# Reordering of the VectorE step in global attention, and interleaving of the up and down products and residual updates in the feed-forward

A Trainium2 kernel in raw Bass, reviewed for correctness before it was run.

## The reference

~~~python
import jax, jax.numpy as jnp
from jax import lax
import numpy as np
D_MODEL = 1024
BATCH = 1
SEQ = 1024
DEPTH = 2
GRID_W = 64
CTX_LEN = 256
HEAD_DIM = 64
NA_HEADS = 4
GA_HEADS = 8
GA_KV_HEADS = 2
WA_HEADS = 4
WA_KV_HEADS = 2
D_MIX = (NA_HEADS + GA_HEADS + WA_HEADS) * HEAD_DIM
NA_WIN_ROWS = 8
NA_WIN_COLS = 16
WA_RADIUS = 128
Q_BLOCK = 128
D_FF = 2816
CONV_W = 3
ROPE_THETA = 10000.0
ROPE_PAIRS_PER_AXIS = HEAD_DIM // 4
EPS = 1e-6
N_MOD = 6
PROJ_SIZES = (NA_HEADS * HEAD_DIM, NA_HEADS * HEAD_DIM, NA_HEADS * HEAD_DIM,
              GA_HEADS * HEAD_DIM, GA_KV_HEADS * HEAD_DIM, GA_KV_HEADS * HEAD_DIM,
              WA_HEADS * HEAD_DIM, WA_KV_HEADS * HEAD_DIM, WA_KV_HEADS * HEAD_DIM)
PROJ_SPLITS = tuple(int(s) for s in np.cumsum(PROJ_SIZES)[:-1])
D_PROJ = int(sum(PROJ_SIZES))
kernel_name = "hymba_style_parallel_heads_dit_block"
def rmsnorm(x, g):
    xf = x.astype(jnp.float32)
    y = xf * lax.rsqrt(jnp.mean(xf * xf, axis=-1, keepdims=True) + EPS)
    return (y * g.astype(jnp.float32)).astype(x.dtype)
def modulate(h, shift, scale):
    return h * (1 + scale) + shift
def axial_rope(n_tokens):
    t = jnp.arange(n_tokens, dtype=jnp.int32)
    row = (t // GRID_W).astype(jnp.float32)
    col = (t % GRID_W).astype(jnp.float32)
    inv = ROPE_THETA ** (-jnp.arange(ROPE_PAIRS_PER_AXIS, dtype=jnp.float32) / ROPE_PAIRS_PER_AXIS)
    ang = jnp.concatenate([row[:, None] * inv, col[:, None] * inv], axis=-1)
    return jnp.cos(ang), jnp.sin(ang)
def apply_rope(x, cos, sin):
    xf = x.astype(jnp.float32)
    half = HEAD_DIM // 2
    x1, x2 = xf[..., :half], xf[..., half:]
    c = cos[None, :, None, :]
    s = sin[None, :, None, :]
    return jnp.concatenate([x1 * c - x2 * s, x1 * s + x2 * c], axis=-1).astype(x.dtype)
def dense_attn(q, k, v, sink=None):
    B, Lq, H, d = q.shape
    KVH = k.shape[2]
    G = H // KVH
    qg = q.reshape(B, Lq, KVH, G, d)
    s = jnp.einsum('bqkgd,bskd->bkgqs', qg, k).astype(jnp.float32) * (d ** -0.5)
    if sink is not None:
        sk = jnp.broadcast_to(sink.reshape(KVH, G)[None, :, :, None, None].astype(jnp.float32),
                              s.shape[:-1] + (1,))
        p = jax.nn.softmax(jnp.concatenate([s, sk], axis=-1), axis=-1)[..., :-1]
    else:
        p = jax.nn.softmax(s, axis=-1)
    o = jnp.einsum('bkgqs,bskd->bqkgd', p.astype(v.dtype), v)
    return o.reshape(B, Lq, H, d)
def neighbourhood_attn(q, k, v, kc, vc, rpb):
    B, S, H, d = q.shape
    rows = S // GRID_W
    kr = min(NA_WIN_ROWS, rows)
    kw = NA_WIN_COLS
    qg = q.reshape(B, rows, GRID_W, H, d)
    kg = k.reshape(B, rows, GRID_W, H, d)
    vg = v.reshape(B, rows, GRID_W, H, d)
    col = jnp.arange(GRID_W)
    col_idx = jnp.clip(col - kw // 2, 0, GRID_W - kw)[:, None] + jnp.arange(kw)[None]
    dc = col_idx - col[:, None]
    row = jnp.arange(rows)
    row_start = jnp.clip(row - kr // 2, 0, rows - kr)
    scale = d ** -0.5
    def one_row(args):
        r, rs, q_r = args
        k_nb = lax.dynamic_slice_in_dim(kg, rs, kr, axis=1)[:, :, col_idx]
        v_nb = lax.dynamic_slice_in_dim(vg, rs, kr, axis=1)[:, :, col_idx]
        dr = rs + jnp.arange(kr) - r
        bias = rpb[:, dr[:, None, None] + NA_WIN_ROWS - 1, dc[None] + NA_WIN_COLS - 1]
        bias = bias.transpose(0, 2, 1, 3).astype(jnp.float32)
        s_loc = jnp.einsum('bwhd,brwchd->bhwrc', q_r, k_nb).astype(jnp.float32) * scale + bias[None]
        s_loc = s_loc.reshape(B, H, GRID_W, kr * kw)
        s_ctx = jnp.einsum('bwhd,bchd->bhwc', q_r, kc).astype(jnp.float32) * scale
        p = jax.nn.softmax(jnp.concatenate([s_loc, s_ctx], axis=-1), axis=-1).astype(v.dtype)
        p_loc = p[..., :kr * kw].reshape(B, H, GRID_W, kr, kw)
        p_ctx = p[..., kr * kw:]
        return (jnp.einsum('bhwrc,brwchd->bwhd', p_loc, v_nb)
                + jnp.einsum('bhwc,bchd->bwhd', p_ctx, vc))
    o = lax.map(one_row, (row, row_start, qg.swapaxes(0, 1)))
    return o.swapaxes(0, 1).reshape(B, S, H, d)
def global_gqa(q, k, v, kc, vc):
    B, S, H, d = q.shape
    k_all = jnp.concatenate([k, kc], axis=1)
    v_all = jnp.concatenate([v, vc], axis=1)
    nb = S // Q_BLOCK
    qb = q.reshape(B, nb, Q_BLOCK, H, d).swapaxes(0, 1)
    o = lax.map(lambda qi: dense_attn(qi, k_all, v_all), qb)
    return o.swapaxes(0, 1).reshape(B, S, H, d)
def window_gqa(q, k, v, kc, vc, sink):
    B, S, H, d = q.shape
    KVH = k.shape[2]
    G = H // KVH
    nb = S // Q_BLOCK
    span = Q_BLOCK + 2 * WA_RADIUS
    pad = ((0, 0), (WA_RADIUS, WA_RADIUS), (0, 0), (0, 0))
    kp = jnp.pad(k, pad)
    vp = jnp.pad(v, pad)
    idx = (jnp.arange(nb) * Q_BLOCK)[:, None] + jnp.arange(span)[None]
    kb = kp[:, idx]
    vb = vp[:, idx]
    kpos = idx - WA_RADIUS
    qpos = jnp.arange(S).reshape(nb, Q_BLOCK)
    valid = ((jnp.abs(qpos[:, :, None] - kpos[:, None, :]) <= WA_RADIUS)
             & (kpos[:, None, :] >= 0) & (kpos[:, None, :] < S))
    qb = q.reshape(B, nb, Q_BLOCK, KVH, G, d)
    scale = d ** -0.5
    s_loc = jnp.einsum('bnqkgd,bnskd->bnkgqs', qb, kb).astype(jnp.float32) * scale
    s_loc = jnp.where(valid[None, :, None, None], s_loc, -jnp.inf)
    s_ctx = jnp.einsum('bnqkgd,bckd->bnkgqc', qb, kc).astype(jnp.float32) * scale
    s_sink = jnp.broadcast_to(sink.reshape(KVH, G)[None, None, :, :, None, None].astype(jnp.float32),
                              s_loc.shape[:-1] + (1,))
    p = jax.nn.softmax(jnp.concatenate([s_loc, s_ctx, s_sink], axis=-1), axis=-1).astype(v.dtype)
    L = kc.shape[1]
    o = (jnp.einsum('bnkgqs,bnskd->bnqkgd', p[..., :span], vb)
         + jnp.einsum('bnkgqc,bckd->bnqkgd', p[..., span:span + L], vc))
    return o.reshape(B, S, H, d)
def token_mix(h, hc, w_in, q_gain, k_gain, rpb, sink, w_out, cos, sin, with_ctx_out):
    B, S, _ = h.shape
    L = hc.shape[1]
    heads = lambda t: t.reshape(t.shape[:-1] + (-1, HEAD_DIM))
    qa, ka, va, qb, kb, vb, qw, kw, vw = [heads(t) for t in jnp.split(h @ w_in, PROJ_SPLITS, axis=-1)]
    qca, kca, vca, qcb, kcb, vcb, qcw, kcw, vcw = [heads(t) for t in jnp.split(hc @ w_in, PROJ_SPLITS, axis=-1)]
    qb = apply_rope(rmsnorm(qb, q_gain), cos, sin)
    kb = apply_rope(rmsnorm(kb, k_gain), cos, sin)
    kcb = rmsnorm(kcb, k_gain)
    qw = apply_rope(qw, cos, sin)
    kw = apply_rope(kw, cos, sin)
    oa = neighbourhood_attn(qa, ka, va, kca, vca, rpb)
    ob = global_gqa(qb, kb, vb, kcb, vcb)
    ow = window_gqa(qw, kw, vw, kcw, vcw, sink)
    out = jnp.concatenate([oa, ob, ow], axis=2).reshape(B, S, D_MIX) @ w_out
    if not with_ctx_out:
        return out, None
    oca = dense_attn(qca, kca, vca)
    ocb = dense_attn(rmsnorm(qcb, q_gain), kcb, vcb)
    ocw = dense_attn(qcw, kcw, vcw, sink)
    out_c = jnp.concatenate([oca, ocb, ocw], axis=2).reshape(B, L, D_MIX) @ w_out
    return out, out_c
def conv_ffn(h, w_up, conv_w, conv_b, w_down):
    a, b = jnp.split(h @ w_up, 2, axis=-1)
    n = a.shape[1]
    half = CONV_W // 2
    ap = jnp.pad(a, ((0, 0), (half, half), (0, 0)))
    a = sum(ap[:, j:j + n] * conv_w[j] for j in range(CONV_W)) + conv_b
    return (jax.nn.silu(a) * b) @ w_down
def setup_inputs(seed: int = 0) -> dict:
    key = jax.random.key(seed)
    ks = jax.random.split(key, 20)
    f32 = jnp.float32
    nrm = lambda k, shape, s: jax.random.normal(k, shape, f32) * s
    D = D_MODEL
    return {
        "x": nrm(ks[0], (BATCH, SEQ, D), 1.0),
        "c": nrm(ks[1], (BATCH, D), 1.0),
        "ctx": nrm(ks[2], (BATCH, CTX_LEN, D), 1.0),
        "c_ctx": nrm(ks[3], (D,), 1.0),
        "attn_norm": 1.0 + nrm(ks[4], (DEPTH, D), 0.05),
        "ffn_norm": 1.0 + nrm(ks[5], (DEPTH, D), 0.05),
        "w_mod": nrm(ks[6], (DEPTH, D, N_MOD * D), 0.5 * D ** -0.5),
        "b_mod": nrm(ks[7], (DEPTH, N_MOD * D), 0.02),
        "w_in": nrm(ks[8], (DEPTH, D, D_PROJ), D ** -0.5),
        "q_gain": 1.0 + nrm(ks[9], (DEPTH, HEAD_DIM), 0.05),
        "k_gain": 1.0 + nrm(ks[10], (DEPTH, HEAD_DIM), 0.05),
        "na_rpb": nrm(ks[11], (DEPTH, NA_HEADS, 2 * NA_WIN_ROWS - 1, 2 * NA_WIN_COLS - 1), 0.1),
        "wa_sink": nrm(ks[12], (DEPTH, WA_HEADS), 0.5),
        "w_out": nrm(ks[13], (DEPTH, D_MIX, D), D_MIX ** -0.5),
        "w_up": nrm(ks[14], (DEPTH, D, 2 * D_FF), D ** -0.5),
        "conv_w": nrm(ks[15], (DEPTH, CONV_W, D_FF), CONV_W ** -0.5),
        "conv_b": nrm(ks[16], (DEPTH, D_FF), 0.01),
        "w_down": nrm(ks[17], (DEPTH, D_FF, D), D_FF ** -0.5),
        "final_norm": 1.0 + nrm(ks[18], (D,), 0.05),
    }
def reference(x, c, ctx, c_ctx, attn_norm, ffn_norm, w_mod, b_mod, w_in, q_gain, k_gain,
              na_rpb, wa_sink, w_out, w_up, conv_w, conv_b, w_down, final_norm):
    S = x.shape[1]
    cos, sin = axial_rope(S)
    c_act = jax.nn.silu(c)
    cc_act = jax.nn.silu(c_ctx)
    cx = ctx
    for l in range(DEPTH):
        last = l == DEPTH - 1
        mx = (c_act @ w_mod[l] + b_mod[l])[:, None, :]
        mc = cc_act @ w_mod[l] + b_mod[l]
        sh_a, sc_a, gt_a, sh_f, sc_f, gt_f = jnp.split(mx, N_MOD, axis=-1)
        csh_a, csc_a, cgt_a, csh_f, csc_f, cgt_f = jnp.split(mc, N_MOD, axis=-1)
        h = modulate(rmsnorm(x, attn_norm[l]), sh_a, sc_a)
        hc = modulate(rmsnorm(cx, attn_norm[l]), csh_a, csc_a)
        o, oc = token_mix(h, hc, w_in[l], q_gain[l], k_gain[l], na_rpb[l], wa_sink[l], w_out[l],
                          cos, sin, not last)
        x = x + gt_a * o
        x = x + gt_f * conv_ffn(modulate(rmsnorm(x, ffn_norm[l]), sh_f, sc_f),
                                w_up[l], conv_w[l], conv_b[l], w_down[l])
        if not last:
            cx = cx + cgt_a * oc
            cx = cx + cgt_f * conv_ffn(modulate(rmsnorm(cx, ffn_norm[l]), csh_f, csc_f),
                                       w_up[l], conv_w[l], conv_b[l], w_down[l])
    return rmsnorm(x, final_norm)
_drawn_inputs = setup_inputs
def setup_inputs(seed=0):
    import zlib
    import numpy as np
    out = dict(_drawn_inputs(seed))
    spreads = {}
    factors = {'attn_norm': 8.0,
     'q_gain': 8.0,
     'k_gain': 8.0,
     'na_rpb': 8.0,
     'wa_sink': 8.0,
     'conv_b': 8.0}
    for name, (base, spread) in spreads.items():
        noise = np.random.default_rng([zlib.crc32(name.encode()), seed]).standard_normal(out[name].shape)
        drawn = base * np.exp(spread * noise) if base else spread * noise
        out[name] = __import__('jax').numpy.asarray(drawn.astype(out[name].dtype))
    for name, factor in factors.items():
        out[name] = (out[name] * factor).astype(out[name].dtype)
    return out
~~~

## The kernel before

This version passed the check below.

Parts that the change does not touch are left out, as marked.

~~~python
from contextlib import ExitStack
import concourse.bass as bass
import numpy as np
from concourse import mybir
F32 = mybir.dt.float32
F32R = mybir.dt.float32r
ALU = mybir.AluOpType
ACT = mybir.ActivationFunctionType
AX = mybir.AxisListType
P = 128
D = 1024
KT = D // P
SEQ, CTX = 1024, 256
TOK = SEQ + CTX
DEPTH = 2
GRID_W = 64
HD = 64
NA_ROWS, NA_COLS = 8, 16
F = 2816
FT = F // P
N_MOD = 6
EPS = 1e-6
MASKED = -1.0e38
QSCALE = HD ** -0.5
CHUNKS = [(0, 512), (512, 512), (1024, 256)]
NQ = SEQ // P
NB = TOK // P
BT = 2 * NA_ROWS - 1
BC = 2 * NA_COLS - 1
BIW = 9
NA_Q, NA_K, NA_V = 0, 256, 512
GA_Q, GA_K, GA_V = 768, 1280, 1408
WA_Q, WA_K, WA_V = 1536, 1792, 1920
V_TILES = [(NA_V, NA_V + 64), (NA_V + 128, NA_V + 192), (GA_V, GA_V + 64), (WA_V, WA_V + 64)]
QK_TILES = ([(NA_Q + 128 * i, NA_Q + 128 * i + 64) for i in range(2)]
# ... lines 36 to 39 left out
QK_NA_Q, QK_NA_K, QK_GA_Q, QK_GA_K, QK_WA_K, QK_WA_Q = 0, 2, 4, 8, 9, 10
O_NA, O_GA, O_WA = 0, 2, 6
O_ROWS = ([(128 * i, 128 * i + 64) for i in range(2)]
          + [(256 + 64 * i, 256 + 64 * (i + 4)) for i in range(4)]
          + [(768 + 64 * i, 768 + 64 * (i + 2)) for i in range(2)])
CONSTS = {}
# ... lines 46 to 51 left out
N_CONST = _at
# ... lines 53 to 86 left out
def program(nc, a):
    ctx = ExitStack()
    with ctx:
        KB = 1024
# ... lines 91 to 107 left out
        def sem(name):
            s = phases[-1].stack.enter_context(nc.semaphore(name))
            phases[-1].sems.append(s)
            return s
        ps = ctx.enter_context(nc.psum_tensor("ps", [P, 8, 512], F32))
        BIG, RING, XAT, QKAT, FIX = 0, 80 * KB, 104 * KB, 144 * KB, 204 * KB
# ... lines 114 to 184 left out
        x_spill = nc.dram_tensor("x_spill", [P, KT, TOK], F32)
        def load():
# ... lines 187 to 192 left out
            NCH = DEPTH * 12
# ... lines 194 to 297 left out
        def norm(l, w, toks, spill=False, final=False):
# ... lines 299 to 304 left out
            with nc.Block() as blk:
# ... lines 306 to 350 left out
                def _(dve):
# ... lines 352 to 363 left out
                    for c, (t0, n) in enumerate(chunks):
                        dve.wait_ge(s_sqrt, c + 1)
                        dve.reciprocal(rstd[:, t0:t0 + n], rstd[:, t0:t0 + n]).then_inc(s_rs, 1)
                    dve.wait_ge(s_rs, len(chunks))
                    if final:
                        for k in range(KT):
# ... lines 370 to 380 left out
                    for k in range(KT + 1):
# ... lines 382 to 389 left out
                        if k >= 1:
                            kk = k - 1
                            for i, (t0, n, v) in enumerate(segs):
                                dve.wait_ge(s_hi, ns * kk + i + 1)
                                dve.scalar_tensor_tensor(out=h_lo[:, kk, t0:t0 + n], in0=nt[:, kk % 2, t0:t0 + n],
                                                         scalar=modv[:, l * 48 + 3 * w * KT + kk, v:v + 1],
                                                         in1=h_hi[:, kk, t0:t0 + n].bitcast(F32),
                                                         op0=ALU.add, op1=ALU.subtract).then_inc(s_lo, 1)
        def three_pass(pe, out, wh, wl, mh, ml):
            n = len(wh)
            for p_, (w_, m_) in enumerate(((wh, mh), (wh, ml), (wl, mh))):
# ... lines 401 to 403 left out
        class Tiles:
# ... lines 405 to 408 left out
            def split_hi(self, act, i, s, first=False):
                act.wait_ge(self.raw[s], 32 * i + 32)
                if not first:
                    act.wait_ge(self.mm, self.n * (2 * i + s - 1))
                act.activation(w_hi[:, s], w_raw[:, s], ACT.Copy).then_inc(self.hi, 1)
            def split_lo(self, dve, i, s):
                dve.wait_ge(self.hi, 2 * i + s + 1)
# ... lines 416 to 426 left out
        def project_in(l):
# ... lines 428 to 434 left out
            NG = len(cols) // 2
# ... lines 436 to 569 left out
        NA, GA, WA = "na", "ga", "wa"
# ... lines 571 to 582 left out
        def attention(l, kind, q_tiles):
# ... lines 584 to 591 left out
            U = 2 * q_tiles
# ... lines 593 to 624 left out
            def ot_after(u):
                return (u - 2) // 2 if u % 2 == 0 and u >= 2 else None
            def pt_runs(u, bl):
                ws = [blocks[u][b][1] for b in bl]
                out, k0 = [], 0
# ... lines 630 to 635 left out
            with nc.Block() as blk:
# ... lines 637 to 646 left out
                def _(act):
# ... lines 648 to 662 left out
                    def exp(i, u):
                        act.wait_ge(s_mx, i * U + u + 1)
                        if u >= 2:
                            act.wait_ge(s_tr, i * g_at[U] + g_at[u - 1])
                            act.wait_ge(s_ri, i * U + u - 1)
                        if kind == GA:
# ... lines 669 to 672 left out
                        else:
                            if kind == WA:
                                act.activation(col(s1, u), col(skc, u), ACT.Exp, bias=col(nmx, u)).then_inc(s_ex, 1)
                            act.activation(prob[:, u % 2, 0:total[u]], prob[:, u % 2, 0:total[u]], ACT.Exp,
                                           bias=col(nmx, u), accum_out=col(s0, u)).then_inc(s_ex, 1)
                    def pt_part(i, u):
                        for g, bl in enumerate(groups[u]):
                            act.wait_ge(s_tr, i * g_at[U] + g_at[u] + g + 1)
                            if g == 0 and u >= 1:
                                act.wait_ge(s_pv, i * U + u)
# ... lines 683 to 711 left out
                def _(pe):
                    def qk_product(i, u):
# ... lines 714 to 726 left out
                        m.then_inc(s_qk, 1)
                    def transposes(i, u, gs):
                        for g in gs:
                            if g == 0:
                                pe.wait_ge(s_ex, i * ex_at[U] + ex_at[u + 1])
                            n_ = g_at[u] + g
                            if n_ >= 2:
                                pe.wait_ge(s_pl, i * g_at[U] + n_ - 1)
                            for k, b in reversed(list(enumerate(groups[u][g]))):
                                c, w_, _ = blocks[u][b]
# ... lines 737 to 739 left out
                    def value_product(i, u):
                        h0 = HD * (u % 2)
                        pe.wait_ge(s_pl, i * g_at[U] + g_at[u + 1])
                        if u >= 1:
                            pe.wait_ge(s_oe, i * U + u)
# ... lines 745 to 790 left out
                def _(dve):
# ... lines 792 to 808 left out
                    def q_part(i, t):
                        dve.wait_ge(s_qh, i * q_tiles + t + 1)
                        dve.scalar_tensor_tensor(out=q_lo[:, t % 2:t % 2 + 1, :],
                                                 in0=qk[:, bass.ds(q0 + i, 1), t * P:(t + 1) * P], scalar=QSCALE,
                                                 in1=q_hi[:, t % 2:t % 2 + 1, :].bitcast(F32), op0=ALU.mult,
                                                 op1=ALU.subtract).then_inc(s_ql, 1)
                    def maximum(i, u):
                        dve.wait_ge(s_qk, i * U + u + 1)
                        m0 = i * mp_at[U] + mp_at[u]
                        if u >= 2:
                            dve.wait_ge(s_ex, i * ex_at[U] + ex_at[u - 1])
                        if kind == GA:
                            n = min(total[u], 1024)
                            dve.tensor_reduce(col(part, u), scores(u, 0, n), AX.X, ALU.max).then_inc(s_mp, 1)
                            if total[u] > 1024:
                                dve.tensor_reduce(col(mx, u), scores(u, 1024, total[u] - 1024), AX.X, ALU.max)\
                                    .then_inc(s_mp, 1)
                                dve.wait_ge(s_mp, m0 + 2)
                                dve.tensor_scalar(col(nmx, u), col(part, u), col(mx, u), -1.0, ALU.max, ALU.mult)\
                                    .then_inc(s_mx, 1)
                            else:
                                dve.wait_ge(s_mp, m0 + 1)
                                dve.tensor_scalar(col(nmx, u), col(part, u), -1.0, None, ALU.mult).then_inc(s_mx, 1)
                            return
                        lo, n, bias = span[u]
                        if u >= 2:
                            dve.wait_ge(s_tr, i * g_at[U] + g_at[u - 1])
                        dve.memset(tick, 0.0)
                        init = MASKED if kind == NA else col(skc, u)
# ... lines 838 to 844 left out
                        dve.tensor_tensor_reduce(prob[:, u % 2, n:n + CTX], scores(u, n, CTX), zeros[:, :], 1.0,
                                                 init, ALU.add, ALU.max, col(mx, u)).then_inc(s_mp, 1)
                        dve.wait_ge(s_mp, m0 + n_mp[u])
                        if n:
                            dve.tensor_scalar(col(nmx, u), col(part, u), col(mx, u), -1.0, ALU.max, ALU.mult)\
                                .then_inc(s_mx, 1)
                        else:
                            dve.tensor_scalar(col(nmx, u), col(mx, u), -1.0, None, ALU.mult).then_inc(s_mx, 1)
                    def pt_part(i, u):
                        for g, bl in enumerate(groups[u]):
                            n_ = g_at[u] + g
                            dve.wait_ge(s_ph, i * g_at[U] + n_ + 1)
                            for k0, k1, rows in pt_runs(u, bl):
                                m = dve.tensor_tensor(pt_lo[0:rows, bl[0] + k0:bl[0] + k1, :],
# ... lines 859 to 907 left out
                    with dve.Fori(0, pairs) as i:
# ... lines 909 to 930 left out
                        for u in range(U):
# ... lines 932 to 938 left out
                            if u + 2 < U:
                                maximum(i, u + 2)
                            if u + 1 < U:
                                inverse(i, u + 1)
# ... lines 943 to 945 left out
        def global_attention(l, q_tiles):
# ... lines 947 to 953 left out
            for gi, ts in enumerate(qgroups):
                group_first.append(len(units))
                for s in range(2):
                    batches.append((ts, s))
                    for pos, t in enumerate(ts):
                        units.append((gi, t, s, pos, len(batches) - 1))
            U, NBT, NG_ = len(units), len(batches), len(qgroups)
            k_first = [0 if t < NQ else SEQ for _, t, _, _, _ in units]
            n_bl = [(TOK - k) // P for k in k_first]
            groups = [[range(j, min(j + 4, n)) for j in range(0, n, 4)] for n in n_bl]
            g_at = [sum(len(groups[v]) for v in range(u)) for u in range(U + 1)]
            n_mp = [2 if n > 8 else 1 for n in n_bl]
            mp_at = [sum(n_mp[:u]) for u in range(U + 1)]
# ... lines 967 to 980 left out
            with nc.Block() as blk:
# ... lines 982 to 988 left out
                def _(act):
                    def q_part(i, gi):
                        if gi >= 2:
                            act.wait_ge(s_qk, i * U + group_first[gi - 1])
                        t0, n = qgroups[gi][0] * P, len(qgroups[gi]) * P
                        act.activation(gq_hi[:, gi % 2:gi % 2 + 1, 0:n], qk[:, bass.ds(QK_GA_Q + i, 1), t0:t0 + n],
                                       ACT.Copy, scale=QSCALE).then_inc(s_qh, 1)
                    def exp(i, u):
                        act.wait_ge(s_mx, i * U + u + 1)
                        if u >= 2:
                            act.wait_ge(s_tr, i * g_at[U] + g_at[u - 1])
                        for c, n in parts(u):
                            act.activation(prob[:, u % 2, c:c + n], scores(u, c, n), ACT.Exp, bias=col(nmx, u))\
                                .then_inc(s_ex, 1)
                    def pt_part(i, u):
                        _, _, _, pos, bt = units[u]
                        for g, bl in enumerate(groups[u]):
                            n_ = g_at[u] + g
                            if g == 0 and pos == 0 and bt >= 1:
                                act.wait_ge(s_pv, i * NBT + bt)
                            act.wait_ge(s_tr, i * g_at[U] + n_ + 1)
                            act.activation(gp_hi[:, bl[0]:bl[-1] + 1, pos * P:(pos + 1) * P],
                                           ps[:, 5 + n_ % 2, 0:len(bl) * P].rearrange("p (b c) -> p b c", c=P),
                                           ACT.Copy).then_inc(s_ph, 1)
                    def out_part(i, bt):
                        ts, s = batches[bt]
                        h, n, t0 = slice(HD * s, HD * s + HD), len(ts) * P, ts[0] * P
                        act.wait_ge(s_of, i * NBT + bt + 1)
                        act.activation(o_hi[h, bass.ds(O_GA + i, 1), t0:t0 + n],
# ... lines 1018 to 1023 left out
                    with act.Fori(0, pairs) as i:
                        q_part(i, 0)
                        exp(i, 0)
                        for u in range(U):
                            if u + 1 < U:
                                exp(i, u + 1)
                            pt_part(i, u)
                            gi = units[u][0]
                            if u == group_first[gi] and gi + 1 < NG_:
                                q_part(i, gi + 1)
                            if u - 1 in ends:
# ... lines 1035 to 1038 left out
                def _(pe):
                    def qk_product(i, u):
# ... lines 1041 to 1045 left out
                        for c in range(0, n_bl[u] * P, 512):
                            n = min(512, n_bl[u] * P - c)
                            if c >= 1024 and u >= 1:
                                pe.wait_ge(s_ex, i * mp_at[U] + mp_at[u])
                            k0 = k_first[u] + c
                            m = three_pass(pe, scores(u, c, n), [gq_hi[h, gi % 2, pos * P:(pos + 1) * P]],
                                           [gq_lo[h, gi % 2, pos * P:(pos + 1) * P]], [k_hi[h, k0:k0 + n]],
                                           [k_lo[h, k0:k0 + n]])
                        m.then_inc(s_qk, 1)
                    def transposes(i, u, gs):
                        for g in gs:
                            if g == 0:
                                pe.wait_ge(s_ex, i * mp_at[U] + mp_at[u + 1])
                            n_ = g_at[u] + g
                            if n_ >= 2:
                                pe.wait_ge(s_pl, i * g_at[U] + n_ - 1)
                            for k, b in enumerate(groups[u][g]):
                                m = pe.transpose(ps[:, 5 + n_ % 2, k * P:(k + 1) * P],
                                                 prob[:, u % 2, b * P:(b + 1) * P], ident[:, :])
                            m.then_inc(s_tr, 1)
                    def value_product(i, u):
                        bt = units[u][4]
                        ts, s = batches[bt]
                        n, kt = len(ts) * P, k_first[u] // P
                        pe.wait_ge(s_pl, i * g_at[U] + g_at[u + 1])
                        if bt >= 1:
                            pe.wait_ge(s_of, i * NBT + bt)
                        three_pass(pe, ps[:, 7, 0:n], [gv_hi[:, s, kt + b, :] for b in range(n_bl[u])],
                                   [gv_lo[:, s, kt + b, :] for b in range(n_bl[u])],
                                   [gp_hi[:, b, 0:n] for b in range(n_bl[u])],
# ... lines 1076 to 1078 left out
                    with pe.Fori(0, pairs) as i:
                        qk_product(i, 0)
                        qk_product(i, 1)
                        for u in range(U):
                            ng_ = len(groups[u])
                            transposes(i, u, range(min(2, ng_)))
                            if u + 2 < U:
# ... lines 1086 to 1090 left out
                @blk.vector
                def _(dve):
                    def q_part(i, gi):
                        t0, n = qgroups[gi][0] * P, len(qgroups[gi]) * P
                        dve.wait_ge(s_qh, i * NG_ + gi + 1)
                        dve.scalar_tensor_tensor(out=gq_lo[:, gi % 2:gi % 2 + 1, 0:n],
                                                 in0=qk[:, bass.ds(QK_GA_Q + i, 1), t0:t0 + n], scalar=QSCALE,
                                                 in1=gq_hi[:, gi % 2:gi % 2 + 1, 0:n].bitcast(F32), op0=ALU.mult,
                                                 op1=ALU.subtract).then_inc(s_ql, 1)
                    def maximum(i, u):
                        dve.wait_ge(s_qk, i * U + u + 1)
                        if u >= 2:
                            dve.wait_ge(s_ex, i * mp_at[U] + mp_at[u - 1])
                        for t_, (c, n) in zip((part, mx), parts(u)):
                            dve.tensor_reduce(col(t_, u), scores(u, c, n), AX.X, ALU.max).then_inc(s_mp, 1)
                        dve.wait_ge(s_mp, i * mp_at[U] + mp_at[u + 1])
                        if n_mp[u] == 2:
                            dve.tensor_scalar(col(nmx, u), col(part, u), col(mx, u), -1.0, ALU.max, ALU.mult)\
                                .then_inc(s_mx, 1)
                        else:
                            dve.tensor_scalar(col(nmx, u), col(part, u), -1.0, None, ALU.mult).then_inc(s_mx, 1)
                    def pt_part(i, u):
                        pos = units[u][3]
                        for g, bl in enumerate(groups[u]):
                            n_ = g_at[u] + g
                            dve.wait_ge(s_ph, i * g_at[U] + n_ + 1)
                            dve.tensor_tensor(p_lo(bl[0], len(bl))[:, :, pos * P:(pos + 1) * P],
                                              ps[:, 5 + n_ % 2, 0:len(bl) * P].rearrange("p (b c) -> p b c", c=P),
                                              gp_hi[:, bl[0]:bl[-1] + 1, pos * P:(pos + 1) * P].bitcast(F32),
                                              ALU.subtract).then_inc(s_pl, 1)
                    def out_part(i, bt):
                        ts, s = batches[bt]
                        n, t0 = len(ts) * P, ts[0] * P
                        h, other = slice(HD * s, HD * s + HD), slice(HD * (1 - s), HD * (1 - s) + HD)
                        dve.wait_ge(s_pv, i * NBT + bt + 1)
                        dve.reciprocal(grv[h, 0:n], ps[other, 7, 0:n]).then_inc(s_rv, 1)
                        dve.wait_ge(s_rv, i * NBT + bt + 1)
                        dve.tensor_tensor(go[h, 0:n], ps[h, 7, 0:n], grv[h, 0:n], ALU.mult).then_inc(s_of, 1)
                    def out_low(i, bt):
                        ts, s = batches[bt]
                        n, t0 = len(ts) * P, ts[0] * P
                        h = slice(HD * s, HD * s + HD)
                        dve.wait_ge(s_oh, i * NBT + bt + 1)
                        dve.tensor_tensor(o_lo[h, bass.ds(O_GA + i, 1), t0:t0 + n],
                                          go[h, 0:n].rearrange("p (a c) -> p a c", a=1),
                                          o_hi[h, bass.ds(O_GA + i, 1), t0:t0 + n].bitcast(F32), ALU.subtract)\
                            .then_inc(s_ol, 1)
                    dve.wait_ge(s_kvh, 1)
                    dve.tensor_tensor(k_lo[:, :], qk[:, QK_GA_K, :], k_hi[:, :].bitcast(F32), ALU.subtract)\
                        .then_inc(s_kv, 1)
                    for s in range(2):
                        dve.wait_ge(s_kvh, s + 2)
                        d0 = HD * s
                        dve.tensor_tensor(gv_lo[:, s, :, d0:d0 + HD], v_tm[:, :, 256 + d0:320 + d0],
                                          gv_hi[:, s, :, d0:d0 + HD].bitcast(F32), ALU.subtract).then_inc(s_kv, 1)
                    with dve.Fori(0, pairs) as i:
                        q_part(i, 0)
                        maximum(i, 0)
                        maximum(i, 1)
                        for u in range(U):
                            pt_part(i, u)
                            if u - 1 in ends:
                                out_part(i, units[u - 1][4])
                            gi = units[u][0]
                            if u == group_first[gi] and gi + 1 < NG_:
                                q_part(i, gi + 1)
                            if u + 2 < U:
                                maximum(i, u + 2)
                            if u - 1 in ends:
                                out_low(i, units[u - 1][4])
                        out_part(i, NBT - 1)
                        out_low(i, NBT - 1)
                        dve.wait_ge(s_ol, (i + 1) * NBT)
        def project_out(l, toks):
            nm = f"w{l}_"
            chunks = [c for c in CHUNKS if c[0] < toks]
            t = Tiles(nm, chunks)
            s_x = [sem(f"{nm}x{d}") for d in range(KT)]
            with nc.Block() as blk:
                @blk.sync
                def _(sp):
                    def load(g):
                        for half in range(2):
                            pr = slice(HD * half, HD * half + HD)
                            w = a["w_out"][l]
                            n_c = slice(g * P, (g + 1) * P)
                            for t0, n, r0, step in ((O_NA, 2, HD * half, P), (O_GA, 4, 256 + 256 * half, HD),
                                                    (O_WA, 2, 768 + P * half, HD)):
                                src = w[r0:r0 + (n - 1) * step + HD, n_c]
# ... lines 1180 to 1190 left out
                def _(act):
                    for g in range(KT):
                        act.wait_ge(t.raw[g % 2], 96 * (g // 2 + 1))
                        if g >= 2:
                            act.wait_ge(t.mm, t.n * (g - 1))
                        act.activation(w_hi[:, g % 2], w_raw[:, g % 2], ACT.Copy).then_inc(t.hi, 1)
                @blk.tensor
                def _(pe):
# ... lines 1199 to 1206 left out
                        for c, (t0, n) in enumerate(chunks):
                            dve.wait_ge(t.mm, t.n * g + c + 1)
                            v = 0 if t0 < SEQ else 1
                            dve.scalar_tensor_tensor(out=x[:, g, t0:t0 + n], in0=ps[:, 3 * (g % 2) + c, 0:n],
                                                     scalar=modv[:, l * 48 + 2 * KT + g, v:v + 1],
                                                     in1=x[:, g, t0:t0 + n], op0=ALU.mult, op1=ALU.add)\
                                .then_inc(t.out, 1)
                        if g + 2 < KT:
                            t.split_lo(dve, g // 2 + 1, g % 2)
        def feed_forward(l, toks):
            nm = f"f{l}_"
            (s_ra, s_rb, s_rd, s_ahi, s_alo, s_bhi, s_blo, s_dhi, s_dlo, s_up, s_dn, s_ae, s_cv, s_sg, s_um,
             s_uh, s_ul, s_xu, s_ze) = [sem(nm + n) for n in (
                 "ra", "rb", "rd", "ahi", "alo", "bhi", "blo", "dhi", "dlo", "up", "dn", "ae", "cv", "sg", "um",
                 "uh", "ul", "xu", "ze")]
            chunks = [c for c in CHUNKS if c[0] < toks]
            nch = len(chunks)
            at_ = [t0 if t0 < SEQ else t0 + 1 for t0, _ in chunks]
            CW = SEQ if toks == SEQ else TOK + 1
            NP_ = KT * nch
            PER = NP_ // (2 * nch)
            wup = a["w_up"][l].rearrange("(k p) n -> p k n", p=P)
            wdn = a["w_down"][l]
            def steps(eng, body):
                body(0, 0)
                body(1, 1)
                with eng.Fori(1, FT // 2 - 1) as i:
                    for s in range(2):
                        body(2 * i + s, s)
                body(FT - 2, 0)
                body(FT - 1, 1, last=True)
            with nc.Block() as blk:
                @blk.gpsimd
                def _(g):
                    zc = [0, SEQ + 1] + ([TOK + 2] if toks > SEQ else [])
                    for c in zc:
                        g.memset(a_pad[:, c:c + 1], 0.0).then_inc(s_ze, 1)
                @blk.sync
                def _(sp):
                    def load(j):
                        c = (bass.ds(j * P, P) if not isinstance(j, int) else slice(j * P, j * P + P))
                        cb = (bass.ds(j * P + F, P) if not isinstance(j, int) else slice(F + j * P, F + j * P + P))
                        return c, cb
                    def body(j, s, last=False):
# ... lines 1251 to 1262 left out
                    steps(sp, body)
                @blk.tensor
                def _(pe):
                    def down(j, r, ms):
                        for m_ in ms:
                            if m_ == 0:
                                pe.wait_ge(s_ul, nch * j + nch)
                                pe.wait_ge(s_dlo, j + 1)
                            if not (isinstance(j, int) and j == 0 and m_ < 2):
                                pe.wait_ge(s_xu, NP_ * j + m_ - 1)
                            d, (t0, n) = m_ // nch, chunks[m_ % nch]
                            three_pass(pe, ps[:, 6 + m_ % 2, 0:n], [wd_hi[:, r, d * P:(d + 1) * P]],
                                       [wd_lo[:, r, d * P:(d + 1) * P]], [u_hi[:, r, t0:t0 + n]],
                                       [u_lo[:, r, t0:t0 + n]]).then_inc(s_dn, 1)
                    def body(j, s, last=False):
                        zero = isinstance(j, int) and j == 0
                        for q in range(2):
                            pe.wait_ge(s_alo if q == 0 else s_blo, j + 1)
                            for c, (t0, n) in enumerate(chunks):
                                if not zero:
                                    pe.wait_ge(s_ae if q == 0 else s_um, nch * (j - 1) + c + 1)
                                three_pass(pe, ps[:, 3 * q + c, 0:n], [w_hi[:, q, k, :] for k in range(KT)],
                                           [w_lo[:, q, k, :] for k in range(KT)],
                                           [h_hi[:, k, t0:t0 + n] for k in range(KT)],
                                           [h_lo[:, k, t0:t0 + n] for k in range(KT)]).then_inc(s_up, 1)
                                if not zero:
                                    m0 = (q * nch + c) * PER
                                    down(j - 1, 1 - s, range(m0, m0 + PER))
                        if last:
                            down(j, s, range(NP_))
                    steps(pe, body)
                @blk.scalar
                def _(act):
                    def split(dst, src, loaded, done, j):
                        act.wait_ge(loaded, 16 * j + 16)
                        act.activation(dst, src, ACT.Copy).then_inc(done, 1)
                    def body(j, s, last=False):
                        zero = isinstance(j, int) and j == 0
                        small = isinstance(j, int) and j < 2
                        for c, (t0, n) in enumerate(chunks):
                            act.wait_ge(s_up, 2 * nch * j + c + 1)
                            if c == 0 and not zero:
                                act.wait_ge(s_cv, 3 * j)
                            act.activation(a_pad[:, at_[c] + 1:at_[c] + 1 + n], ps[:, c, 0:n], ACT.Copy)\
                                .then_inc(s_ae, 1)
                        if not last:
                            act.wait_ge(s_up, 2 * nch * j + nch)
                            split(w_hi[:, 0], w_raw[:, 0], s_ra, s_ahi, j + 1)
                        if not small:
                            act.wait_ge(s_dn, NP_ * (j - 1))
                        split(wd_hi[:, s, :], wd_raw[:, :], s_rd, s_dhi, j)
                        act.wait_ge(s_cv, 3 * j + 3)
                        if not zero:
                            act.wait_ge(s_ul, nch * j)
                        act.activation(gate[:, 0:CW], conv[:, 0:CW], ACT.Silu).then_inc(s_sg, 1)
                        for c, (t0, n) in enumerate(chunks):
                            act.wait_ge(s_um, nch * j + c + 1)
                            act.activation(u_hi[:, s, t0:t0 + n], gate[:, at_[c]:at_[c] + n], ACT.Copy)\
                                .then_inc(s_uh, 1)
                        if not last:
                            act.wait_ge(s_up, 2 * nch * (j + 1))
                            split(w_hi[:, 1], w_raw[:, 1], s_rb, s_bhi, j + 1)
                    split(w_hi[:, 0], w_raw[:, 0], s_ra, s_ahi, 0)
                    split(w_hi[:, 1], w_raw[:, 1], s_rb, s_bhi, 0)
                    steps(act, body)
                @blk.vector
                def _(dve):
                    def split(dst, src, hi, ready, done, j):
                        dve.wait_ge(ready, j + 1)
                        dve.tensor_tensor(dst, src, hi.bitcast(F32), ALU.subtract).then_inc(done, 1)
                    def update(j, ms):
                        for m_ in ms:
                            d, (t0, n) = m_ // nch, chunks[m_ % nch]
                            v = 0 if t0 < SEQ else 1
                            dve.wait_ge(s_dn, NP_ * j + m_ + 1)
                            if m_ == 0 and not (isinstance(j, int) and j == 0):
                                dve.wait_ge(s_xu, NP_ * j)
                            dve.scalar_tensor_tensor(out=x[:, d, t0:t0 + n], in0=ps[:, 6 + m_ % 2, 0:n],
                                                     scalar=modv[:, l * 48 + 5 * KT + d, v:v + 1],
                                                     in1=x[:, d, t0:t0 + n], op0=ALU.mult, op1=ALU.add)\
                                .then_inc(s_xu, 1)
                    def wcol(stage_no, row):
                        return vec[:, stage_no, (bass.ds(row, 1) if not isinstance(row, int) else slice(row, row + 1))]
                    def low(j, s, c):
                        t0, n = chunks[c]
                        dve.wait_ge(s_uh, nch * j + c + 1)
                        dve.tensor_tensor(u_lo[:, s, t0:t0 + n], gate[:, at_[c]:at_[c] + n],
                                          u_hi[:, s, t0:t0 + n].bitcast(F32), ALU.subtract).then_inc(s_ul, 1)
                    def body(j, s, last=False):
                        zero = isinstance(j, int) and j == 0
                        if not zero:
                            update(j - 1, range(PER * nch))
                        dve.wait_ge(s_ae, nch * j + nch)
                        if not zero:
                            dve.wait_ge(s_sg, j)
                        dve.tensor_scalar(conv[:, 0:CW], a_pad[:, 1:1 + CW], wcol(2 + l, j + FT),
                                          wcol(1, j + (32 + l * FT)), ALU.mult, ALU.add).then_inc(s_cv, 1)
                        dve.wait_ge(s_cv, 3 * j + 1)
                        dve.scalar_tensor_tensor(out=conv[:, 0:CW], in0=a_pad[:, 0:CW], scalar=wcol(2 + l, j),
                                                 in1=conv[:, 0:CW], op0=ALU.mult, op1=ALU.add).then_inc(s_cv, 1)
                        dve.wait_ge(s_cv, 3 * j + 2)
                        dve.scalar_tensor_tensor(out=conv[:, 0:CW], in0=a_pad[:, 2:2 + CW],
                                                 scalar=wcol(2 + l, j + 2 * FT), in1=conv[:, 0:CW],
                                                 op0=ALU.mult, op1=ALU.add).then_inc(s_cv, 1)
                        if not last:
                            split(w_lo[:, 0], w_raw[:, 0], w_hi[:, 0], s_ahi, s_alo, j + 1)
                        split(wd_lo[:, s, :], wd_raw[:, :], wd_hi[:, s, :], s_dhi, s_dlo, j)
                        dve.wait_ge(s_sg, j + 1)
                        for c, (t0, n) in enumerate(chunks):
                            if not zero:
                                m0 = (nch + c) * PER
                                update(j - 1, range(m0, m0 + PER))
                            if c >= 1:
                                low(j, s, c - 1)
                            dve.wait_ge(s_up, nch * (2 * j + 1) + c + 1)
                            dve.tensor_tensor(gate[:, at_[c]:at_[c] + n], ps[:, 3 + c, 0:n],
                                              gate[:, at_[c]:at_[c] + n], ALU.mult).then_inc(s_um, 1)
                        low(j, s, nch - 1)
                        if not last:
                            split(w_lo[:, 1], w_raw[:, 1], w_hi[:, 1], s_bhi, s_blo, j + 1)
                        else:
                            update(j, range(NP_))
                    dve.wait_ge(s_ze, 3 if toks > SEQ else 2)
                    split(w_lo[:, 0], w_raw[:, 0], w_hi[:, 0], s_ahi, s_alo, 0)
                    split(w_lo[:, 1], w_raw[:, 1], w_hi[:, 1], s_bhi, s_blo, 0)
                    steps(dve, body)
        with Phase():
            load()
        for l in range(DEPTH):
            last = l == DEPTH - 1
            toks = SEQ if last else TOK
            with Phase():
                norm(l, 0, TOK, spill=True)
# ... lines 1396 to 1410 left out
_INS = ["x", "c", "ctx", "c_ctx", "attn_norm", "ffn_norm", "w_mod", "b_mod", "w_in", "q_gain", "k_gain",
        "na_rpb", "wa_sink", "w_out", "w_up", "conv_w", "conv_b", "w_down", "final_norm"]
def kernel(**inputs):
# ... lines 1414 to 1417 left out
    for name in _INS:
# ... lines 1419 to 1422 left out
        args[name] = nc.dram_tensor(f"in_{name}", v.shape, F32, kind="ExternalInput").ap()
    arrays["in_consts"] = shape_constants()
    args["consts"] = nc.dram_tensor("in_consts", (P, N_CONST), F32, kind="ExternalInput").ap()
    args["out"] = nc.dram_tensor("out_x", (SEQ, D), F32, kind="ExternalOutput").ap()
# ... lines 1427 to 1430 left out
~~~

## The change

The change is meant to shorten stalls between TensorE and VectorE. In global attention the row maximum for unit u+2 is taken after the first probability group of unit u, so that ScalarE's next exponential can start earlier. In the feed-forward each down product of the previous step is spread into the 24-matmul up product instead of following it in a block of four. VectorE's residual updates are slotted between the convolution steps to keep pace, and the arithmetic should not change.

~~~diff
--- before.py
+++ after.py
@@ -1108,12 +1108,12 @@
                             dve.tensor_scalar(col(nmx, u), col(part, u), col(mx, u), -1.0, ALU.max, ALU.mult)\
                                 .then_inc(s_mx, 1)
                         else:
                             dve.tensor_scalar(col(nmx, u), col(part, u), -1.0, None, ALU.mult).then_inc(s_mx, 1)
-                    def pt_part(i, u):
+                    def pt_part(i, u, gs):
                         pos = units[u][3]
-                        for g, bl in enumerate(groups[u]):
-                            n_ = g_at[u] + g
+                        for g in gs:
+                            bl, n_ = groups[u][g], g_at[u] + g
                             dve.wait_ge(s_ph, i * g_at[U] + n_ + 1)
                             dve.tensor_tensor(p_lo(bl[0], len(bl))[:, :, pos * P:(pos + 1) * P],
                                               ps[:, 5 + n_ % 2, 0:len(bl) * P].rearrange("p (b c) -> p b c", c=P),
                                               gp_hi[:, bl[0]:bl[-1] + 1, pos * P:(pos + 1) * P].bitcast(F32),
@@ -1147,16 +1147,17 @@
                         q_part(i, 0)
                         maximum(i, 0)
                         maximum(i, 1)
                         for u in range(U):
-                            pt_part(i, u)
+                            pt_part(i, u, [0])
+                            if u + 2 < U:
+                                maximum(i, u + 2)
+                            pt_part(i, u, range(1, len(groups[u])))
                             if u - 1 in ends:
                                 out_part(i, units[u - 1][4])
                             gi = units[u][0]
                             if u == group_first[gi] and gi + 1 < NG_:
                                 q_part(i, gi + 1)
-                            if u + 2 < U:
-                                maximum(i, u + 2)
                             if u - 1 in ends:
                                 out_low(i, units[u - 1][4])
                         out_part(i, NBT - 1)
                         out_low(i, NBT - 1)
@@ -1224,8 +1225,9 @@
             at_ = [t0 if t0 < SEQ else t0 + 1 for t0, _ in chunks]
             CW = SEQ if toks == SEQ else TOK + 1
             NP_ = KT * nch
             PER = NP_ // (2 * nch)
+            gaps = [3 * KT - 1 - 5 * (PER - 1 - p_) for p_ in range(PER)]
             wup = a["w_up"][l].rearrange("(k p) n -> p k n", p=P)
             wdn = a["w_down"][l]
             def steps(eng, body):
                 body(0, 0)
@@ -1280,15 +1282,18 @@
                             pe.wait_ge(s_alo if q == 0 else s_blo, j + 1)
                             for c, (t0, n) in enumerate(chunks):
                                 if not zero:
                                     pe.wait_ge(s_ae if q == 0 else s_um, nch * (j - 1) + c + 1)
-                                three_pass(pe, ps[:, 3 * q + c, 0:n], [w_hi[:, q, k, :] for k in range(KT)],
-                                           [w_lo[:, q, k, :] for k in range(KT)],
-                                           [h_hi[:, k, t0:t0 + n] for k in range(KT)],
-                                           [h_lo[:, k, t0:t0 + n] for k in range(KT)]).then_inc(s_up, 1)
-                                if not zero:
-                                    m0 = (q * nch + c) * PER
-                                    down(j - 1, 1 - s, range(m0, m0 + PER))
+                                m0 = (q * nch + c) * PER
+                                products = [(w_, h_, k) for w_, h_ in ((w_hi, h_hi), (w_hi, h_lo), (w_lo, h_hi))
+                                            for k in range(KT)]
+                                for at, (w_, h_, k) in enumerate(products):
+                                    m = pe.matmul(ps[:, 3 * q + c, 0:n], w_[:, q, k, :], h_[:, k, t0:t0 + n],
+                                                  start=at == 0, stop=at == len(products) - 1)
+                                    if at == len(products) - 1:
+                                        m.then_inc(s_up, 1)
+                                    if not zero and at in gaps:
+                                        down(j - 1, 1 - s, [m0 + gaps.index(at)])
                         if last:
                             down(j, s, range(NP_))
                     steps(pe, body)
                 @blk.scalar
@@ -1349,30 +1354,36 @@
                         dve.tensor_tensor(u_lo[:, s, t0:t0 + n], gate[:, at_[c]:at_[c] + n],
                                           u_hi[:, s, t0:t0 + n].bitcast(F32), ALU.subtract).then_inc(s_ul, 1)
                     def body(j, s, last=False):
                         zero = isinstance(j, int) and j == 0
+                        m0 = PER * nch
                         if not zero:
-                            update(j - 1, range(PER * nch))
+                            update(j - 1, range(m0))
                         dve.wait_ge(s_ae, nch * j + nch)
                         if not zero:
                             dve.wait_ge(s_sg, j)
                         dve.tensor_scalar(conv[:, 0:CW], a_pad[:, 1:1 + CW], wcol(2 + l, j + FT),
                                           wcol(1, j + (32 + l * FT)), ALU.mult, ALU.add).then_inc(s_cv, 1)
+                        if not zero:
+                            update(j - 1, [m0])
                         dve.wait_ge(s_cv, 3 * j + 1)
                         dve.scalar_tensor_tensor(out=conv[:, 0:CW], in0=a_pad[:, 0:CW], scalar=wcol(2 + l, j),
                                                  in1=conv[:, 0:CW], op0=ALU.mult, op1=ALU.add).then_inc(s_cv, 1)
+                        if not zero:
+                            update(j - 1, [m0 + 1])
                         dve.wait_ge(s_cv, 3 * j + 2)
                         dve.scalar_tensor_tensor(out=conv[:, 0:CW], in0=a_pad[:, 2:2 + CW],
                                                  scalar=wcol(2 + l, j + 2 * FT), in1=conv[:, 0:CW],
                                                  op0=ALU.mult, op1=ALU.add).then_inc(s_cv, 1)
+                        if not zero:
+                            update(j - 1, range(m0 + 2, m0 + PER))
                         if not last:
                             split(w_lo[:, 0], w_raw[:, 0], w_hi[:, 0], s_ahi, s_alo, j + 1)
                         split(wd_lo[:, s, :], wd_raw[:, :], wd_hi[:, s, :], s_dhi, s_dlo, j)
                         dve.wait_ge(s_sg, j + 1)
                         for c, (t0, n) in enumerate(chunks):
-                            if not zero:
-                                m0 = (nch + c) * PER
-                                update(j - 1, range(m0, m0 + PER))
+                            if not zero and c >= 1:
+                                update(j - 1, range(m0 + c * PER, m0 + (c + 1) * PER))
                             if c >= 1:
                                 low(j, s, c - 1)
                             dve.wait_ge(s_up, nch * (2 * j + 1) + c + 1)
                             dve.tensor_tensor(gate[:, at_[c]:at_[c] + n], ps[:, 3 + c, 0:n],
~~~

## The check

The check is the build for the chip, then a run in the instruction-level simulator with its race detector on. The run must end, and the outputs must be finite and agree with the reference within bounds. The ways it can end:

A. it passes
B. a data race: two accesses to the same memory (SBUF, PSUM or DRAM) that nothing orders, a PSUM bank conflict among them
C. a semaphore race: a wait that different increments can meet, or an increment or clear that is not ordered with a wait and can change what the wait sees
D. deadlock or hang: instructions wait on each other for ever, whether the build finds the cycle, the simulator stops, or the run times out
E. NaN or inf turns up in an output or on the way
F. wrong values: finite, but they differ from the reference by more than the check allows
G. a read of memory that was never written or still holds another tile's data, or an access out of bounds
H. the build refuses the kernel: no space, an operand or instruction that the hardware rules do not allow, or a check of the builder such as low-precision accumulation
I. the chip stops the program with an error

## The review, before the run

**Feed-forward, TensorE against VectorE (deadlock).** `PER` is 4 for both layers, so `gaps` is [8, 13, 18, 23]. Three down products now precede the `s_up` increment of their chunk, so every wait in `down` must be met without that increment.

- Down 0 of step j-1 needs `s_ul` at `nch*j` and `s_dlo` at j. Both come from VectorE's body j-1, which needs only `s_up` values of step j-1.
- Down m needs `s_xu >= NP_*(j-1)+m-1`, that is, update m-2. With nch=3, downs 0..11 fall in q=0. VectorE's `update(j - 1, range(m0))` comes first in its body and, apart from VectorE's own earlier updates, waits only on `s_dn`, so the two alternate freely.
- In q=1, c=0, downs 12 and 13 need updates 10 and 11, already in that first run.
- Down 14 needs update 12, placed after the first convolution step. That step needs `s_ae` for all q=0 chunks, and their `s_up` increments are already past.
- Down 15 needs update 13. Updates 14 and 15 need downs 14 and 15, which need nothing later on VectorE.
- In q=1, c=1, downs 16 and 17 need updates 14 and 15, before the splits. Down 18 needs update 16, after the c=0 gate product, whose `s_up` was raised at the end of chunk c=0.
- Updates 16..19 pair with downs 16..19; c=2 repeats the pattern. With nch=2, `m0` is 8 and the chain has the same shape.

The `s_alo` and `s_dlo` splits now follow updates m0..m0+3. Those need q=1, c=0 of the same step, which needs `s_blo` from the body before. No cycle appears.

**Counts.** Updates cover 0..m0-1, m0, m0+1, m0+2..m0+3, then four for each c from 1. That is `NP_` in total, each once and in order. Downs cover `(q*nch+c)*4+p_`, also each once. Step 0 has neither, j=1 keeps the `j == 0` exemption, and the last step drains through unchanged code.

**PSUM.** The up group stays open in bank `3*q+c` while down groups open and close in banks 6 and 7. The Trainium skill's PSUM page says a starting matmul clears written bits only in its own bank, so the partial up sum survives. Bank reuse is still guarded by `s_ae`, `s_um` and `s_xu`.

**SBUF reuse.** Downs read slot `1 - s`; ScalarE and VectorE write slot `s`. ScalarE's `act.wait_ge(s_dn, NP_ * (j - 1))` and VectorE's completed updates cover the older reader. `conv` keeps its `s_cv` and `s_sg` waits. Successive writes to `x` keep the `s_xu` wait at m=0.

**Numerics.** The inlined product order (hi·hi, hi·lo, lo·hi, k inner) is `three_pass`'s order; start falls on product 0 and stop on product 23.

**Global attention.** `maximum(i, u + 2)` waits for `qk_product(u+2)`, which TensorE issues right after `transposes` of groups 0 and 1. Group 1 needs `s_pl >= g_at[u]`, all of unit u-1, which VectorE has finished. The third score chunk needs `exp(u+1)`, which ScalarE issues before `pt_part(u)` and whose maximum was taken one iteration earlier. Group 2 needs only `s_pl` at `g_at[u]+1`, supplied by `pt_part(i, u, [0])`. `value_product` waits on older `s_of` values and on `s_pl`, neither of which blocks this product. Units with one group get an empty second range. Banks 5 and 6 keep their `s_pl` guard, and the `nmx` column keeps its `s_ex` guard.

**Least trusted place.** `maximum(u+2)` now precedes `q_part(gi+1)`. A non-final query group of one tile has two units, so unit u+2 would need the q part not yet made, and the engines would lock. The definition of `qgroups` is not shown. The code's layout points to groups of up to four tiles: bank 7 holds 512 columns, there are eight main tiles, and the two context tiles have a different `k_first`. The expected groups are 4, 4 and 2, or 4 and 4. At a group's first unit, u+2 then stays inside the group.

Chances: A 0.91, B 0.02, C 0.01, D 0.04, E 0.003, F 0.01, G 0.003, H 0.003, I 0.001.

Forecast: A.

## The result

The version passed the check.

## Which parts matter

Each of these was run through the same check:

- the change without its part at lines 1228 to 1290 (from `wup = a["w_up"][l].rearrange("(k p) n -> p k n", p=P)`) of the kernel before: passed the check

## Why

The run passed, so no wait was left unmet and the race detector found no unordered access on the shapes used. The code shows why for the riskiest places.

**Down products inside an open up product.** `PER` is 4 and `gaps` is [8, 13, 18, 23]. Three downs are therefore issued before the matmul that carries `m.then_inc(s_up, 1)`; the fourth follows it.
- Each down m, except downs 0 and 1 of step 0, waits at `pe.wait_ge(s_xu, NP_ * j + m_ - 1)`, which for m of at least 2 means update m-2.
- In the first half, VectorE's `update(j - 1, range(m0))` stands before `dve.wait_ge(s_ae, nch * j + nch)`, so apart from VectorE's own earlier updates it waits on `s_dn` alone and alternates with the downs.
- With three chunks, `m0` is 12. In the second half's first chunk, downs 12 and 13 need updates 10 and 11, which belong to that run. Downs 14 and 15 need updates 12 and 13, which follow convolution steps that need, of TensorE's work in this step, only the finished first half.
- Down 18 needs update 16. Update 16 follows the first gate product, whose `s_up` was raised in the chunk before.

A small slip here would hang. Suppose update 12 stood behind `dve.wait_ge(s_up, nch * (2 * j + 1) + c + 1)` for c = 0. On TensorE, down 14 is issued after product 18 and the `s_up` increment sits on product 23. On VectorE, the `s_up` wait would come first and update 12 second. TensorE would wait for update 12, and VectorE for product 23. With the old block of four after the product, the same slip would not lock at this place, since `s_up` was raised first. Neither variant was run.

**Accumulation.** The up group uses bank `3 * q + c` and the downs use banks 6 and 7. A down's start flag therefore does not disturb the partial up sum. `start=at == 0` opens the group at its first product, and the hi·hi, hi·lo, lo·hi order matches the three operand pairs of `three_pass`.

**Each update once.** Updates run 0..m0-1, m0, m0+1, m0+2..m0+3, and then four per later chunk. The guard `if not zero and c >= 1:` keeps the c = 0 block from running twice. Without it, four extra additions would be made from banks 6 and 7, which by then hold down 14 or later, and `s_xu` would run ahead of the bank reads (not run).

**Global attention.** The early `maximum(i, u + 2)` needs the score product of u+2.
- The third score chunk needs `exp(i, u + 1)`, whose maximum VectorE took one trip earlier, or before the loop for u = 0.
- Transposes of group 2 need `s_pl` at `g_at[u] + 1`, which `pt_part(i, u, [0])` supplies before the maximum.
- The second call starts at 1: `range(1, len(groups[u]))`. Starting at 0 would raise `s_pl` once too often per unit and free banks 5 and 6 before they were read (not run).
- `out_low` now follows `out_part` more closely. Its `s_oh` comes from ScalarE work after `pt_part(u)`, which by then waits for nothing later on VectorE.

**What the run with a part left out decides.** Without the TensorE interleave, the new VectorE orders still passed. They therefore fit both the block of four and the spread form, and the interleave is not needed for correctness.

**Not settled.** The attention part alone, the VectorE feed-forward part alone, and the interleave with the old VectorE order were not run. `maximum(u + 2)` before `q_part(gi + 1)` holds only if a non-final query group has at least two tiles. The definition of `qgroups` is left out above, so the pass speaks only for the groups this kernel forms. No timing is shown, so any gain in speed is open.

## On a chip

Nothing shown ran on a chip, so speed and real engine timing stay open. That an up sum survives while groups start in other banks rests on the Trainium skill's PSUM page, which gives the cleared region on trn2 as measured: the one bank of the output, in the quadrants written.

## The review in hindsight

The review forecast A and was right. The deciding step was the walk through downs 14 and 18: "Down 14 needs update 12, placed after the first convolution step" and "Down 18 needs update 16, after the c=0 gate product, whose `s_up` was raised at the end of chunk c=0". It matched each down's `s_xu` wait with the VectorE line that performs that update, then checked what that line waits for. That is the chain the interleave could have closed into a cycle.

It also tallied the updates, which closes the danger of a duplicated c = 0 block, and it named the real assumption left in the attention part, the size of `qgroups`.

One small gap is real. Moving `maximum` also brings `out_low` directly behind `out_part` and any `q_part`, and the review did not trace the `s_oh` wait in that new place. The ScalarE order, as far as it is printed (the lines under its `if u - 1 in ends:` are left out), closes it: by then VectorE has finished `pt_part(u)` and has already given the maximum that `exp(u + 1)` needs.

## What to carry to other kernels

When work is moved inside a product that used to precede it, list which waits now stand before the product's completion increment, and check that none is met only by work that comes, on its own engine or through another engine, after a wait for that increment. When a loop body is cut into pieces, add up the pieces and confirm that each index runs once and in order. Where groups are open together, check which PSUM bank and quadrants each start flag clears. A run with one side of a two-engine reordering left out gives evidence, for the shapes run, on whether the other side depends on it.
